# A change to a kernel

A Trainium2 kernel in Tile. Each change is traced through the code before it is run; then its result is given, and at the end why.

## The inputs

From the reference program:

~~~python
D_MODEL = 1024
BATCH = 1
SEQ = 512
DEPTH = 1
N_HEADS = 8
HEAD_DIM = D_MODEL // (2 * N_HEADS)
ATTN_WIDTH = N_HEADS * 2 * HEAD_DIM
ROT_DIM = HEAD_DIM // 4
ROPE_THETA = 500000.0
Q_BLOCK = 128
POOL_WINDOWS = (2, 4, 8, 16)
N_POOL_GROUPS = len(POOL_WINDOWS)
POOL_WIDTH = D_MODEL
POOL_GROUP_DIM = POOL_WIDTH // N_POOL_GROUPS
IN_COLS = POOL_WIDTH + 3 * ATTN_WIDTH + 2 * D_MODEL
N_EXPERTS = 16
EC_CAPACITY_FACTOR = 2
D_FF = ((8 * D_MODEL // 3 + 255) // 256) * 256
RMS_EPS = 1e-6
POS_OFFSET_MAX = 1024
kernel_name = "hybrid_pool_diffattn_ec_moe_encoder"
_drawn_inputs = setup_inputs
def setup_inputs(seed: int = 0) -> dict:
    key = jax.random.key(seed)
    ks = jax.random.split(key, 24)
    f32 = jnp.float32
    nrm = lambda k, shape, fan_in: jax.random.normal(k, shape, f32) * (fan_in ** -0.5)
    x = jax.random.normal(ks[0], (BATCH, SEQ, D_MODEL), f32)
    offsets = jax.random.randint(ks[1], (BATCH, 1), 0, POS_OFFSET_MAX, dtype=jnp.int32)
    positions = offsets + jnp.arange(SEQ, dtype=jnp.int32)[None, :]
    return {
        "x": x,
        "positions": positions,
        "g_mix": 1.0 + 0.02 * jax.random.normal(ks[2], (DEPTH, D_MODEL), f32),
        "w_in": nrm(ks[3], (DEPTH, D_MODEL, IN_COLS), D_MODEL),
        "w_pool_mix": nrm(ks[4], (DEPTH, N_POOL_GROUPS, POOL_GROUP_DIM, POOL_GROUP_DIM), POOL_GROUP_DIM),
        "pool_scale": 1.0 + 0.02 * jax.random.normal(ks[5], (DEPTH, POOL_WIDTH), f32),
        "w_pool_out": nrm(ks[6], (DEPTH, POOL_WIDTH, D_MODEL), POOL_WIDTH),
        "lam_q1": 0.1 * jax.random.normal(ks[7], (DEPTH, HEAD_DIM), f32),
        "lam_k1": 0.1 * jax.random.normal(ks[8], (DEPTH, HEAD_DIM), f32),
        "lam_q2": 0.1 * jax.random.normal(ks[9], (DEPTH, HEAD_DIM), f32),
        "lam_k2": 0.1 * jax.random.normal(ks[10], (DEPTH, HEAD_DIM), f32),
        "g_subln": 1.0 + 0.02 * jax.random.normal(ks[11], (DEPTH, 2 * HEAD_DIM), f32),
        "w_attn_out": nrm(ks[12], (DEPTH, ATTN_WIDTH, D_MODEL), ATTN_WIDTH),
        "w_out": nrm(ks[13], (DEPTH, D_MODEL, D_MODEL), D_MODEL),
        "g_ffn": 1.0 + 0.02 * jax.random.normal(ks[14], (DEPTH, D_MODEL), f32),
        "w_router": nrm(ks[15], (DEPTH, D_MODEL, N_EXPERTS), D_MODEL),
        "w_gate": nrm(ks[16], (DEPTH, N_EXPERTS, D_MODEL, D_FF), D_MODEL),
        "w_up": nrm(ks[17], (DEPTH, N_EXPERTS, D_MODEL, D_FF), D_MODEL),
        "w_down": nrm(ks[18], (DEPTH, N_EXPERTS, D_FF, D_MODEL), D_FF),
        "g_final": 1.0 + 0.02 * jax.random.normal(ks[19], (D_MODEL,), f32),
    }
def setup_inputs(seed=0):
    import zlib
    import numpy as np
    out = dict(_drawn_inputs(seed))
    spreads = {}
    factors = {'g_mix': 2.764,
     'pool_scale': 4.224,
     'lam_k1': 3.179,
     'lam_q2': 6.756,
     'lam_k2': 8.0,
     'g_subln': 4.671,
     'g_ffn': 4.361,
     'g_final': 2.831}
    for name, (base, spread) in spreads.items():
        noise = np.random.default_rng([zlib.crc32(name.encode()), seed]).standard_normal(out[name].shape)
        drawn = base * np.exp(spread * noise) if base else spread * noise
        out[name] = __import__('jax').numpy.asarray(drawn.astype(out[name].dtype))
    for name, factor in factors.items():
        out[name] = (out[name] * factor).astype(out[name].dtype)
    return out
~~~

## The kernel

This version passes the check below. Lines that stand in the diff are not repeated here, as marked.

~~~python
import math
from contextlib import ExitStack
import numpy as np
import concourse.bass as bass
import concourse.tile as tile
from concourse import mybir
from concourse.masks import make_identity
F32 = mybir.dt.float32
F32R = mybir.dt.float32r
I32 = mybir.dt.int32
AF = mybir.ActivationFunctionType
ALU = mybir.AluOpType
AX = mybir.AxisListType
PSUM = bass.MemoryType.PSUM
P = 128
S = 512
D = 1024
KT = D // P
NTT = S // P
NH = 8
HD = 64
F = 2816
FH = F // 2
NF = F // P
NE = 16
CAP = 64
EPS = 1e-6
ROT = 16
LAM_INIT = 0.8 - 0.6 * math.exp(-0.3 * 0)
WINDOWS = (2, 4, 8, 16)
CHUNKS = ((0, 512), (512, 512), (1024, 384))
TWO_PI = 2.0 * math.pi
C1 = 6.28125
# ... lines 34 to 55 stand in the diff
    def split(dst_h, dst_l, src, eng=None, scale=1.0):
        A.activation(dst_h, src, AF.Copy, scale=scale)
        if isinstance(scale, float):
            (eng or V).tensor_tensor(dst_l, src, dst_h.bitcast(F32), op=ALU.subtract)
        else:
            V.scalar_tensor_tensor(dst_l, src, scale, dst_h.bitcast(F32), op0=ALU.mult, op1=ALU.subtract)
    def mm3(ps, lh, ll, rh, rl, first, last):
        T.matmul(ps, lh, rh, start=first, stop=False)
        T.matmul(ps, lh, rl, start=False, stop=False)
# ... lines 65 to 79 stand in the diff
    rbc = p1.tile([P, S], F32, name="rbc")
    rn = p1.tile([P, NTT], F32, name="rn")
# ... lines 82 to 306 stand in the diff
        mg.append(m)
    psA_cm.__exit__(None, None, None)
    p1_cm.__exit__(None, None, None)
# ... lines 310 to 347 stand in the diff
    s2 = ctx.enter_context(pool("s2", side="right"))
    mw = ctx.enter_context(pool("mw", side="right"))
    psM = ctx.enter_context(tc.tile_pool(name="psM", bufs=1, space=PSUM, reuse_waits="tile"))
    def gu():
# ... lines 352 to 368 stand in the diff
        for k in range(KT):
            T.matmul(pl_[:, :NE], xt[:, k], wr[:, k], start=(k == 0), stop=(k == KT - 1))
        V.tensor_reduce(sm[:, 2:3], pl_[:, :NE], axis=AX.X, op=ALU.max)
        V.scalar_tensor_tensor(sm[:, 3:4], sm[:, 2:3], -1.0, rf[:, t:t + 1], op0=ALU.mult, op1=ALU.mult)
        ex = mw.tile([P, NE], F32, name="ex", bufs=2)
# ... lines 374 to 413 stand in the diff
        nslot[0] += 1
        if i < NS1:
            return s1.tile([P, F], F32, name="sl1", bufs=NS1)
        return s2.tile([P, F], F32, name="sl2", bufs=NS2)
# ... lines 418 to 426 stand in the diff
            for k in range(KT):
                w = slot()
                SP.dma_start(w, a[wname][e, k])
                for i, (c0, n) in enumerate(CHUNKS):
# ... lines 431 to 449 stand in the diff
            SP.dma_start(w[:, :2 * D].rearrange("p (f c) -> p f c", f=2), a["w_down"][e, f0 // 2])
# ... lines 451 to 476 stand in the diff
    d = p % HD
    half = ROT // 2
    inv = 500000.0 ** (-np.arange(half) * 2.0 / ROT)
    cv = np.zeros((P, 16), np.float32)
    cv[:, 0] = np.where(d < ROT, inv[d % half], 0)
    cv[:, 1] = np.where(d < half, -2.0, np.where(d < ROT, 2.0, 0.0))
    cv[:, 2] = 1.0
    cv[:, 3:7] = -0.5
    cv[:, 7] = math.pi / 2
    t = np.arange(S)
    border = np.ones((4, 2, PAD), np.float32)
    for g, w in enumerate(WINDOWS):
        cnt = np.clip(t + w // 2, 0, S) - np.clip(t - w // 2, 0, S)
# ... lines 490 to 499 stand in the diff
    def stat(w):
        n = w.shape[1] // P
        return w.reshape(KT, P, n, P).transpose(2, 1, 0, 3).reshape(n, P, D)
    def pk(v):
        return v.reshape(KT, P).T
    return {
        "x": x.reshape(NTT, P, D),
        "xT": x.T.reshape(KT, P, S),
        "positions": i["positions"].reshape(1, S),
        "g_mix": pk(i["g_mix"]),
        "w_c": stat(np.concatenate([w_in[:, :3 * D], w_in[:, 4 * D:]], axis=1)),
        "w_v": w_in[:, 3 * D:4 * D].reshape(2, 4, P, 4, 256).transpose(3, 0, 2, 1, 4).reshape(4, 2, P, D),
        "w_pool_mix": i["w_pool_mix"].reshape(4, 2, P, 256).transpose(0, 2, 1, 3).reshape(4, P, 512),
        "pool_scale": pk(i["pool_scale"]),
        "w_pool_out": stat(i["w_pool_out"].reshape(D, D)),
        "lam_q1": i["lam_q1"].reshape(1, HD),
        "lam_k1": i["lam_k1"].reshape(1, HD),
        "lam_q2": i["lam_q2"].reshape(1, HD),
        "lam_k2": i["lam_k2"].reshape(1, HD),
        "g_subln": i["g_subln"].reshape(P, 1),
        "w_attn_out": stat(i["w_attn_out"].reshape(D, D)),
        "w_out": i["w_out"].reshape(KT, P, D),
        "g_ffn": pk(i["g_ffn"]),
        "w_router": i["w_router"].reshape(KT, P, NE).transpose(1, 0, 2),
        "w_gate": i["w_gate"].reshape(NE, KT, P, F),
        "w_up": i["w_up"].reshape(NE, KT, P, F),
        "w_down": i["w_down"].reshape(NE, NF // 2, 2, P, D).transpose(0, 1, 3, 2, 4),
        "g_final": i["g_final"].reshape(1, D),
    }
def kernel(**inputs):
    import concourse.bacc as _bacc
    from concourse.bass_utils import run_bass_kernel_spmd as _run
    ins = _layout({k: np.asarray(v) for k, v in inputs.items()})
    ins.update(_shape_constants())
    nc = _bacc.Bacc("TRN2", target_bir_lowering=False, num_devices=1)
    arrays, aps = {}, {}
    for name, v in ins.items():
        v = np.ascontiguousarray(v)
        arrays[f"in_{name}_dram"] = v
        aps[name] = nc.dram_tensor(f"in_{name}_dram", v.shape, mybir.dt.from_np(v.dtype), kind="ExternalInput").ap()
    out = nc.dram_tensor("out_0_dram", (NTT, P, D), F32, kind="ExternalOutput").ap()
    with tile.TileContext(nc) as tc:
        block_kernel(tc, aps, out)
    r = _run(nc, [arrays], core_ids=[0])
    return r.results[0]["out_0_dram"].reshape(1, S, D)
~~~

## The check

Each version is built for the chip and then run in the instruction-level simulator with its race detector on. The run must end, and the outputs must be finite and agree with the reference within bounds. A version can fail by a data race, a semaphore race, a deadlock, NaN or inf, wrong values, a read of memory that it has not written, or a refusal by the build. The simulator fills memory that was never written with NaN and refuses most reads of bytes that still belong to an earlier tile. Tile gives a tile its slot at its first write; tiles of one tag take their slots in the order in which the code first writes them, while other ready work may be reordered; a deadlock over slots is found when the kernel is built. The race detector takes semaphore waits and drains, with what follows from them, as order. Queue order serves between TensorE's matmuls and transposes, except in the row-tile case below; on another engine it does not order a compute instruction's write after an earlier compute instruction's read, whatever the distance. It also counts as data races, when nothing orders them, two engines on one PSUM bank and 32-partition quadrant, reads included; two matmuls from different row tiles of one tiling mode into one bank and quadrant; and two Pool instructions in which different Q7 cores both read or both write the same 16 partitions, the cores being counted from each operand's start partition. A wait on an engine's compute instruction covers its earlier compute instructions. Most reads of SBUF or PSUM bytes last written under another tensor's name are refused, padding included.

## Change 1, to the kernel above

~~~diff
--- before.py
+++ after.py
@@ -34,22 +34,21 @@
 C2 = TWO_PI - C1
 MAGIC = 1.5 * 2.0 ** 23
 PAD = 8
+NS1, NS2 = 8, 4
 def block_kernel(tc, a, out):
     nc = tc.nc
     V, A, G, T, SP = nc.vector, nc.scalar, nc.gpsimd, nc.tensor, nc.sync
     ctx = ExitStack()
     def pool(name, bufs=1, **kw):
         return tc.tile_pool(name=name, bufs=bufs, reuse_waits="tile", **kw)
+    def cols(i, n=P):
+        return slice(i * n, (i + 1) * n)
     cst = ctx.enter_context(pool("cst"))
     ident = cst.tile([P, P], F32, name="ident")
-    make_identity(nc, ident)
     cv = cst.tile([P, 16], F32, name="cv")
-    SP.dma_start(cv, a["consts"])
+    gv = cst.tile([P, 2, KT], F32, name="gv")
     invf, sgn2, ones1 = cv[:, 0:1], cv[:, 1:2], cv[:, 2:3]
     neghalf, halfpi = cv[:, 3:7], cv[:, 7:8]
-    gv = cst.tile([P, 3, KT], F32, name="gv")
-    SP.dma_start(gv[:, 0], a["g_mix"])
-    gsl = cst.tile([P, 1], F32, name="gsl")
     def rsqrt(dst, src, tmp, n):
         V.tensor_scalar(tmp, src, 1.0 / n, EPS, op0=ALU.mult, op1=ALU.add)
         G.tensor_tensor(dst, tmp, neghalf[:, 0:dst.shape[-1]], op=ALU.pow)
@@ -65,15 +64,10 @@
         T.matmul(ps, ll, rh, start=False, stop=last)
     wp_cm = pool("wp", side="right")
     wp = wp_cm.__enter__()
-    toggle = [0]
-    def load_w(src, n=D, pool_l=False):
-        raw = wp.tile([P, D], F32, name="wraw", bufs=3)
-        SP.dma_start(raw[:, :n], src)
-        hl = wp.tile([P, 2, D], F32R, name="whl", bufs=3)
-        split(hl[:, 0, :n], hl[:, 1, :n], raw[:, :n], eng=G if pool_l else V)
-        return hl
     p1_cm = pool("p1")
     p1 = p1_cm.__enter__()
+    psA_cm = tc.tile_pool(name="psA", bufs=2, space=PSUM, reuse_waits="tile")
+    psA = psA_cm.__enter__()
     hT = p1.tile([P, 2, KT, S], F32R, name="hT")
     Ct = p1.tile([P, S], F32, name="Ct")
     St = p1.tile([P, S], F32, name="St")
@@ -82,225 +76,355 @@
     nlam = p1.tile([P, 1], F32, name="nlam")
     psc = p1.tile([P, KT], F32, name="psc")
     gs = p1.tile([P, 1], F32, name="gs")
-    psA_cm = tc.tile_pool(name="psA", bufs=2, space=PSUM, reuse_waits="tile")
-    psA = psA_cm.__enter__()
+    msum = p1.tile([P, KT, S], F32, name="msum")
     def bank(tag):
         return psA.tile([P, S], F32, name=tag, tag=tag)
-    w0 = load_w(a["w_c"][0])
+    queue = []
+    loaded = []
+    def load_next():
+        src, n, eng = queue[len(loaded)]
+        raw = wp.tile([P, D], F32, name="wraw", bufs=3)
+        SP.dma_start(raw[:, :n], src)
+        hl = wp.tile([P, 2, D], F32R, name="whl", bufs=3)
+        split(hl[:, 0, :n], hl[:, 1, :n], raw[:, :n], eng=eng)
+        loaded.append(hl)
+    taken = [0]
+    def weights(ahead=2):
+        i = taken[0]
+        taken[0] += 1
+        while len(loaded) <= min(i + ahead, len(queue) - 1):
+            load_next()
+        return loaded[i]
+    def add_w(src, n=D, eng=None):
+        queue.append((src, n, eng))
+    def acc_k(ps, w, xh, xl):
+        for k in range(KT):
+            mm3(ps, w[:, 0, cols(k)], w[:, 1, cols(k)], xh(k), xl(k), k == 0, k == KT - 1)
+            if k % 2 == 1:
+                yield
+    def hmul(ps, w):
+        return acc_k(ps, w, lambda k: hT[:, 0, k], lambda k: hT[:, 1, k])
+    def run(gen):
+        for _ in gen:
+            pass
+    GROUPS = (3, 2, 1, 0)
+    for g in GROUPS:
+        for j in range(2):
+            add_w(a["w_c"][2 * g + j])
+            if g != 3 and j == 1:
+                add_w(a["w_pool_mix"][g + 1], 512)
+    add_w(a["w_c"][8])
+    add_w(a["w_pool_mix"][0], 512)
+    add_w(a["w_c"][16])
+    add_w(a["w_v"][0, 0])
+    add_w(a["w_v"][0, 1])
+    def plan(h):
+        t = []
+        if h + 1 < NH:
+            t += [("q", h + 1), ("k", h + 1)]
+            if h % 2 == 1:
+                t.append(("v", (h + 1) // 2))
+        t += [("pool", 2 * h), ("pool", 2 * h + 1)] if h < 4 else [("ga", h - 4)]
+        if h == NH - 1:
+            t += [("ga", d) for d in range(4, 6)]
+        return t
+    for h in range(NH):
+        for kind, i in plan(h):
+            if kind == "q":
+                add_w(a["w_c"][8 + i], eng=G)
+            elif kind == "k":
+                add_w(a["w_c"][16 + i], eng=G)
+            elif kind == "v":
+                add_w(a["w_v"][i, 0])
+                add_w(a["w_v"][i, 1])
+            elif kind == "pool":
+                add_w(a["w_c"][24 + i], eng=G)
+                add_w(a["w_pool_out"][i])
+            else:
+                add_w(a["w_c"][32 + i])
+    for d in range(KT):
+        if d >= 6:
+            add_w(a["w_c"][32 + d])
+        add_w(a["w_attn_out"][d])
+    for k in range(KT):
+        add_w(a["w_out"][k])
+    mo = {}
+    def mo_tile(key):
+        mo[key] = p1.tile([P, 2, S], F32R, name="mo", bufs=10)
+        return mo[key]
     with pool("st", side="right") as st:
+        load_next()
+        SP.dma_start(gv[:, 0], a["g_mix"])
+        SP.dma_start(cv, a["consts"])
+        w0 = weights(0)
+        sc0 = psA.tile([P, 2, S], F32, name="sc")
         for k in range(KT):
-            xk = st.tile([P, S], F32, name="xk", bufs=4)
+            xk = st.tile([P, S], F32, name="xk", bufs=5)
             SP.dma_start(xk, a["xT"][k])
             split(hT[:, 0, k], hT[:, 1, k], xk, scale=gv[:, 0, k:k + 1])
-        SP.dma_start(psc, a["pool_scale"])
-        SP.dma_start(gsl, a["g_subln"])
-        V.tensor_scalar(psc, psc, 0.5, None, op0=ALU.mult)
-        V.tensor_scalar(gs, gsl, (1.0 - LAM_INIT) * 0.5, None, op0=ALU.mult)
+        load_next()
+        run(hmul(sc0[:, 0], w0))
         ss = st.tile([P, NTT], F32, name="ss")
         sst = st.tile([P, NTT], F32, name="sst")
-        for t in range(NTT):
-            xn = st.tile([P, D], F32, name="xn", bufs=2)
+        xns = []
+        for t in range(NTT):
+            xn = st.tile([P, D], F32, name="xn", bufs=4)
             SP.dma_start(xn, a["x"][t])
+            xns.append(xn)
+        w1 = weights(1)
+        make_identity(nc, ident)
+        for t in range(NTT):
             junk = st.tile([P, D], F32, name="junk", bufs=1)
-            A.activation(junk, xn, AF.Square, accum_out=ss[:, t:t + 1])
+            A.activation(junk, xns[t], AF.Square, accum_out=ss[:, t:t + 1])
         rsqrt(rn, ss, sst, D)
+        run(hmul(sc0[:, 1], w1))
         pr = bank("at")
         for t in range(NTT):
-            T.transpose(pr[:, t * P:(t + 1) * P], rn[:, t:t + 1].to_broadcast([P, P]), ident)
+            T.transpose(pr[:, cols(t)], rn[:, t:t + 1].to_broadcast([P, P]), ident)
         A.copy(rbc, pr)
-        lv = st.tile([P, 4, HD], F32, name="lv")
-        for i, n in enumerate(("lam_q1", "lam_k1", "lam_q2", "lam_k2")):
-            SP.dma_start(lv[:, i], a[n].to_broadcast([P, HD]))
-        lj = st.tile([P, 2, HD], F32, name="lj")
-        ls = st.tile([P, 2], F32, name="ls")
-        V.tensor_tensor(lj[:, 0], lv[:, 0], lv[:, 1], op=ALU.mult)
-        V.tensor_tensor(lj[:, 1], lv[:, 2], lv[:, 3], op=ALU.mult)
-        V.tensor_reduce(ls, lj, axis=AX.X, op=ALU.add)
-        le = st.tile([P, 2], F32, name="le")
-        A.activation(le, ls, AF.Exp)
-        V.scalar_tensor_tensor(nlam, le[:, 1:2], -LAM_INIT, le[:, 0:1], op0=ALU.add, op1=ALU.subtract)
-        pi = st.tile([P, S], I32, name="pi")
-        SP.dma_start(pi, a["positions"].to_broadcast([P, S]))
-        pf = st.tile([P, S], F32, name="pf")
-        V.tensor_copy(pf, pi)
-        ang = st.tile([P, S], F32, name="ang")
-        V.tensor_scalar(ang, pf, invf, None, op0=ALU.mult)
-        nt = st.tile([P, S], F32, name="nt")
-        V.tensor_scalar(nt, ang, 1.0 / TWO_PI, MAGIC, op0=ALU.mult, op1=ALU.add)
-        V.tensor_scalar(nt, nt, -MAGIC, None, op0=ALU.add)
-        V.scalar_tensor_tensor(ang, nt, -C1, ang, op0=ALU.mult, op1=ALU.add)
-        V.scalar_tensor_tensor(ang, nt, -C2, ang, op0=ALU.mult, op1=ALU.add)
-        sh = st.tile([P, S], F32, name="sh")
-        ch = st.tile([P, S], F32, name="ch")
-        A.activation(sh, ang, AF.Sin, scale=0.5)
-        V.scalar_tensor_tensor(ang, ang, -1.0, ang, op0=ALU.mult, op1=ALU.max)
-        A.activation(ch, ang, AF.Sin, scale=-0.5, bias=halfpi)
-        V.scalar_tensor_tensor(St, sh, sgn2, ch, op0=ALU.mult, op1=ALU.mult)
-        V.tensor_tensor(St, St, rbc, op=ALU.mult)
-        V.tensor_tensor(sh, sh, sh, op=ALU.mult)
-        V.tensor_scalar(sh, sh, -2.0, 1.0, op0=ALU.mult, op1=ALU.add)
-        V.tensor_tensor(Ct, sh, rbc, op=ALU.mult)
-    def ctile(w):
-        ps = bank("ip")
-        for k in range(KT):
-            c = slice(k * P, (k + 1) * P)
-            mm3(ps, w[:, 0, c], w[:, 1, c], hT[:, 0, k], hT[:, 1, k], k == 0, k == KT - 1)
-        return ps
-    mix = []
-    with pool("pl", side="right") as pl:
+        pl_cm = pool("pl", side="right")
+        pl = pl_cm.__enter__()
         bd = pl.tile([P, 4, 2, PAD], F32, name="bd")
         SP.dma_start(bd, a["border"])
-        for g, w in enumerate(WINDOWS):
-            pooled = pl.tile([P, 2, 2, S], F32R, name="pooled", bufs=2)
-            wm = load_w(a["w_pool_mix"][g], n=512)
+        SP.dma_start(psc, a["pool_scale"])
+        V.tensor_scalar(psc, psc, 0.5, None, op0=ALU.mult)
+        pooled = {}
+        def windows(g, sc):
+            w = WINDOWS[g]
+            pooled[g] = pl.tile([P, 2, 2, S], F32R, name="pooled", bufs=2)
+            n = S + 2 * PAD
             for j in range(2):
-                ct = 2 * g + j
-                ps = ctile(w0 if ct == 0 else load_w(a["w_c"][ct]))
-                u = pl.tile([P, S + 2 * PAD], F32, name="u", bufs=2)
+                u = pl.tile([P, n], F32, name="u", bufs=2)
                 V.memset(u[:, 0:PAD], 0.0)
                 V.memset(u[:, S + PAD:], 0.0)
-                V.tensor_tensor(u[:, PAD:S + PAD], ps, rbc, op=ALU.mult)
-                n = S + 2 * PAD
-                cur, lo, hi = u, 0, n
-                sh_ = 1
-                first = True
-                while sh_ < w:
-                    nx = pl.tile([P, n], F32, name="sw", bufs=3)
-                    if first:
+                V.tensor_tensor(u[:, PAD:S + PAD], sc[:, j], rbc, op=ALU.mult)
+                cur, lo, hi, d = u, 0, n, 0
+                while (1 << d) < w:
+                    nx = pl.tile([P, n], F32, name="sw", bufs=2)
+                    if d == 0:
                         V.tensor_tensor(nx[:, 1:n], cur[:, 0:n - 1], cur[:, 1:n], op=ALU.add)
-                        lo, hi = 1, n
-                        first = False
+                        lo = 1
                     else:
-                        d = sh_ // 2
-                        V.tensor_tensor(nx[:, lo + d:hi - d], cur[:, lo:hi - 2 * d], cur[:, lo + 2 * d:hi],
+                        q = 1 << (d - 1)
+                        V.tensor_tensor(nx[:, lo + q:hi - q], cur[:, lo:hi - 2 * q], cur[:, lo + 2 * q:hi],
                                         op=ALU.add)
-                        lo, hi = lo + d, hi - d
+                        lo, hi = lo + q, hi - q
                     cur = nx
-                    sh_ *= 2
+                    d += 1
                 for b, o in ((0, PAD), (1, S)):
                     V.tensor_tensor(cur[:, o:o + PAD], cur[:, o:o + PAD], bd[:, g, b], op=ALU.mult)
                 pq = pl.tile([P, S], F32, name="pq", bufs=2)
                 V.scalar_tensor_tensor(pq, cur[:, PAD:S + PAD], 1.0 / w, u[:, PAD:S + PAD],
                                        op0=ALU.mult, op1=ALU.subtract)
-                split(pooled[:, 0, j], pooled[:, 1, j], pq)
+                split(pooled[g][:, 0, j], pooled[g][:, 1, j], pq)
+        def mix(g):
+            wm = weights()
             for c in range(2):
                 ps = bank("ip")
                 for k in range(2):
                     o = slice(k * 256 + c * P, k * 256 + c * P + P)
-                    mm3(ps, wm[:, 0, o], wm[:, 1, o], pooled[:, 0, k], pooled[:, 1, k], k == 0, k == 1)
-                mt = p1.tile([P, 2, S], F32R, name="mo", bufs=10)
+                    mm3(ps, wm[:, 0, o], wm[:, 1, o], pooled[g][:, 0, k], pooled[g][:, 1, k], k == 0, k == 1)
+                mt = mo_tile(("mix", 2 * g + c))
                 split(mt[:, 0], mt[:, 1], ps, scale=psc[:, 2 * g + c:2 * g + c + 1])
-                mix.append(mt)
-    def kproj(w, xs):
-        ps = bank("ip")
-        for k in range(KT):
-            c = slice(k * P, (k + 1) * P)
-            mm3(ps, w[:, 0, c], w[:, 1, c], xs[k][:, 0], xs[k][:, 1], k == 0, k == KT - 1)
-        return ps
-    def gate(ct, pool_):
-        ps = ctile(load_w(a["w_c"][ct]))
-        z = pool_.tile([P, S], F32, name="gz", bufs=1)
-        V.tensor_tensor(z, ps, rbc, op=ALU.mult)
-        A.activation(z, z, AF.Tanh, scale=0.5)
-        return z
-    msum = p1.tile([P, KT, S], F32, name="msum")
-    def pool_out(d):
-        z = gate(24 + d, p1)
-        ps = kproj(load_w(a["w_pool_out"][d]), mix)
-        V.scalar_tensor_tensor(msum[:, d], z, 1.0, ps, op0=ALU.add, op1=ALU.mult)
-    MASK = list(range(8, 16)) + list(range(8)) + list(range(16, 32))
-    oT = []
-    with pool("at", side="right") as at:
-        def rope_proj(ct, tag):
-            ps = ctile(load_w(a["w_c"][ct], pool_l=True))
-            shf = at.tile([P, S], F32, name="shf", bufs=1)
-            V.stream_shuffle(shf, ps, MASK)
-            t1 = at.tile([P, S], F32, name="t1", bufs=1)
-            V.tensor_tensor(t1, ps, Ct, op=ALU.mult)
-            G.tensor_tensor(shf, shf, St, op=ALU.mult)
-            V.tensor_tensor(t1, t1, shf, op=ALU.add)
-            hl = at.tile([P, 2, S], F32R, name=tag, bufs=2)
-            split(hl[:, 0], hl[:, 1], t1)
-            return hl
-        def v_proj(pair):
-            ws = [load_w(a["w_v"][pair, i]) for i in range(2)]
-            vt = at.tile([P, 2, NTT, 256], F32R, name="vt", bufs=2)
+        def tables():
+            SP.dma_start(gs, a["g_subln"])
+            V.tensor_scalar(gs, gs, (1.0 - LAM_INIT) * 0.5, None, op0=ALU.mult)
+            lv = st.tile([P, 4, HD], F32, name="lv")
+            for i, n in enumerate(("lam_q1", "lam_k1", "lam_q2", "lam_k2")):
+                SP.dma_start(lv[:, i], a[n].to_broadcast([P, HD]))
+            lj = st.tile([P, 2, HD], F32, name="lj")
+            ls = st.tile([P, 2], F32, name="ls")
+            V.tensor_tensor(lj[:, 0], lv[:, 0], lv[:, 1], op=ALU.mult)
+            V.tensor_tensor(lj[:, 1], lv[:, 2], lv[:, 3], op=ALU.mult)
+            V.tensor_reduce(ls, lj, axis=AX.X, op=ALU.add)
+            le = st.tile([P, 2], F32, name="le")
+            pi, ang, nt, sh, ch = (st.tile([P, S], F32, name="xk", bufs=5) for _ in range(5))
+            pi = pi.bitcast(I32)
+            SP.dma_start(pi, a["positions"].to_broadcast([P, S]))
+            V.tensor_copy(ang, pi)
+            V.tensor_scalar(ang, ang, invf, None, op0=ALU.mult)
+            V.tensor_scalar(nt, ang, 1.0 / TWO_PI, MAGIC, op0=ALU.mult, op1=ALU.add)
+            V.tensor_scalar(nt, nt, -MAGIC, None, op0=ALU.add)
+            V.scalar_tensor_tensor(ang, nt, -C1, ang, op0=ALU.mult, op1=ALU.add)
+            V.scalar_tensor_tensor(ang, nt, -C2, ang, op0=ALU.mult, op1=ALU.add)
+            A.activation(sh, ang, AF.Sin, scale=0.5)
+            V.scalar_tensor_tensor(ang, ang, -1.0, ang, op0=ALU.mult, op1=ALU.max)
+            A.activation(ch, ang, AF.Sin, scale=-0.5, bias=halfpi)
+            A.activation(le, ls, AF.Exp)
+            V.scalar_tensor_tensor(nlam, le[:, 1:2], -LAM_INIT, le[:, 0:1], op0=ALU.add, op1=ALU.subtract)
+            V.scalar_tensor_tensor(St, sh, sgn2, ch, op0=ALU.mult, op1=ALU.mult)
+            V.tensor_tensor(St, St, rbc, op=ALU.mult)
+            V.tensor_tensor(sh, sh, sh, op=ALU.mult)
+            V.tensor_scalar(sh, sh, -2.0, 1.0, op0=ALU.mult, op1=ALU.add)
+            V.tensor_tensor(Ct, sh, rbc, op=ALU.mult)
+        windows(3, sc0)
+        for g in GROUPS[1:]:
+            sc = psA.tile([P, 2, S], F32, name="sc")
+            for j in range(2):
+                run(hmul(sc[:, j], weights()))
+            windows(g, sc)
+            mix(g + 1)
+            if g == 1:
+                tables()
+        MASK = list(range(8, 16)) + list(range(8)) + list(range(16, 32))
+        at_cm = pool("at", side="right")
+        wq = weights()
+        psq = bank("ip")
+        run(hmul(psq, wq))
+        mix(0)
+        pl_cm.__exit__(None, None, None)
+    at = at_cm.__enter__()
+    def rope(ps, tag):
+        shf = at.tile([P, S], F32, name="shf", bufs=1)
+        V.stream_shuffle(shf, ps, MASK)
+        t1 = at.tile([P, S], F32, name="t1", bufs=1)
+        V.tensor_tensor(t1, ps, Ct, op=ALU.mult)
+        G.tensor_tensor(shf, shf, St, op=ALU.mult)
+        V.tensor_tensor(t1, t1, shf, op=ALU.add)
+        hl = at.tile([P, 2, S], F32R, name=tag, bufs=2)
+        split(hl[:, 0], hl[:, 1], t1)
+        return hl
+    qk, vts, gz = {}, {}, {}
+    def task(kind, i):
+        if kind in ("q", "k"):
+            w = weights()
+            ps = bank("ip")
+            yield from hmul(ps, w)
+            qk[kind, i] = rope(ps, kind)
+        elif kind == "v":
+            ws = (weights(1), weights(1))
+            vt = vts[i] = at.tile([P, 2, NTT, 256], F32R, name="vt", bufs=2)
             for t in range(NTT):
                 ps = bank("ip")
                 for k in range(KT):
-                    w, kk = ws[k // 4], k % 4
-                    c = slice(kk * 256, kk * 256 + 256)
-                    ts_ = slice(t * P, (t + 1) * P)
-                    mm3(ps[:, :256], hT[:, 0, k, ts_], hT[:, 1, k, ts_], w[:, 0, c], w[:, 1, c],
+                    w, c = ws[k // 4], cols(k % 4, 256)
+                    mm3(ps[:, :256], hT[:, 0, k, cols(t)], hT[:, 1, k, cols(t)], w[:, 0, c], w[:, 1, c],
                         k == 0, k == KT - 1)
+                    if k % 4 == 3:
+                        yield
                 split(vt[:, 0, t], vt[:, 1, t], ps[:, :256], scale=rn[:, t:t + 1])
-            return vt
-        def attention(h, q, k, vt):
-            o = at.tile([P, S], F32, name="o", bufs=1)
-            for hf in range(2):
-                aT = at.tile([P, 2, NTT, 256], F32R, name="aT", bufs=2)
-                for qq in range(2):
-                    qs = slice((2 * hf + qq) * P, (2 * hf + qq + 1) * P)
-                    sc = psA.tile([P, 2, S], F32, name="sc")
-                    for m in range(2):
-                        r = slice(m * HD, (m + 1) * HD)
-                        mm3(sc[:, m], q[r, 0, qs], q[r, 1, qs], k[r, 0], k[r, 1], True, True)
-                    sm = at.tile([P, 8], F32, name="sm", bufs=4)
-                    V.tensor_reduce(sm[:, 0:2], sc, axis=AX.X, op=ALU.max)
-                    V.tensor_scalar(sm[:, 2:4], sm[:, 0:2], -0.125, None, op0=ALU.mult)
-                    e = at.tile([P, 2, S], F32, name="e", bufs=2)
-                    for m in range(2):
-                        A.activation(e[:, m], sc[:, m], AF.Exp, bias=sm[:, 2 + m:3 + m], scale=0.125,
-                                     accum_out=sm[:, 4 + m:5 + m])
-                    V.reciprocal(sm[:, 6:8], sm[:, 4:6])
-                    V.tensor_scalar(sm[:, 7:8], sm[:, 7:8], nlam, None, op0=ALU.mult)
-                    V.tensor_scalar(e[:, 1], e[:, 1], sm[:, 7:8], None, op0=ALU.mult)
-                    V.scalar_tensor_tensor(e[:, 0], e[:, 0], sm[:, 6:7], e[:, 1], op0=ALU.mult, op1=ALU.add)
-                    tp = bank("at")
-                    for c in range(NTT):
-                        T.transpose(tp[:, c * P:(c + 1) * P], e[:, 0, c * P:(c + 1) * P], ident)
-                    o_ = slice(qq * P, qq * P + P)
-                    split(aT[:, 0, :, o_], aT[:, 1, :, o_], tp.rearrange("p (c q) -> p c q", c=NTT))
-                po = bank("at")
-                for c in range(NTT):
-                    vs = slice((h % 2) * P, (h % 2) * P + P)
-                    mm3(po[:, :256], vt[:, 0, c, vs], vt[:, 1, c, vs], aT[:, 0, c], aT[:, 1, c],
-                        c == 0, c == NTT - 1)
-                A.copy(o[:, hf * 256:hf * 256 + 256], po[:, :256])
-            o2 = at.tile([P, S], F32, name="o2", bufs=1)
-            A.activation(o2, o, AF.Square)
-            pst = bank("at")
-            for t in range(NTT):
-                T.matmul(pst[:, t:t + 1], o2[:, t * P:(t + 1) * P], ones1, start=True, stop=True)
-            rs = at.tile([P, 2, NTT], F32, name="rs", bufs=2)
-            rsqrt(rs[:, 0], pst[:, 0:NTT], rs[:, 1], P)
-            pr = bank("at")
-            for t in range(NTT):
-                T.transpose(pr[:, t * P:(t + 1) * P], rs[:, 0, t:t + 1].to_broadcast([P, P]), ident)
-            V.scalar_tensor_tensor(o, o, gs, pr, op0=ALU.mult, op1=ALU.mult)
-            ot = p1.tile([P, 2, S], F32R, name="mo", bufs=10)
-            split(ot[:, 0], ot[:, 1], o)
-            oT.append(ot)
-        qk = (rope_proj(8, "q"), rope_proj(16, "k"))
-        vt = v_proj(0)
-        for h in range(NH):
-            nxt = None
-            attention(h, *qk, vt)
-            if h < 4:
-                pool_out(2 * h)
-                pool_out(2 * h + 1)
-            if h + 1 < NH:
-                if h % 2 == 1:
-                    vt = v_proj((h + 1) // 2)
-                qk = (rope_proj(8 + h + 1, "q"), rope_proj(16 + h + 1, "k"))
+        elif kind in ("pool", "ga"):
+            w = weights()
+            ps = bank("ip")
+            yield from hmul(ps, w)
+            z = p1.tile([P, S], F32, name="gz", bufs=5)
+            V.tensor_tensor(z, ps, rbc, op=ALU.mult)
+            A.activation(z, z, AF.Tanh, scale=0.5)
+            if kind == "ga":
+                gz[i] = z
+                return
+            w = weights()
+            ps = bank("ip")
+            yield from acc_k(ps, w, lambda k: mo["mix", k][:, 0], lambda k: mo["mix", k][:, 1])
+            V.scalar_tensor_tensor(msum[:, i], z, 1.0, ps, op0=ALU.add, op1=ALU.mult)
+    UNITS = {"q": 4, "k": 4, "v": 8, "pool": 8, "ga": 4}
+    def chain(tasks):
+        for kind, i in tasks:
+            yield from task(kind, i)
+    qk["q", 0] = rope(psq, "q")
+    run(task("k", 0))
+    run(task("v", 0))
+    def scores(h, qt):
+        q, k = qk["q", h], qk["k", h]
+        sc = psA.tile([P, 2, S], F32, name="sc")
+        for lq, lk in ((0, 0), (0, 1), (1, 0)):
+            for m in range(2):
+                r = cols(m, HD)
+                T.matmul(sc[:, m], q[r, lq, cols(qt)], k[r, lk], start=(lq + lk == 0), stop=(lq == 1))
+        sm = at.tile([P, 8], F32, name="sm", bufs=4)
+        V.tensor_reduce(sm[:, 0:2], sc, axis=AX.X, op=ALU.max)
+        V.tensor_scalar(sm[:, 2:4], sm[:, 0:2], -0.125, None, op0=ALU.mult)
+        e = at.tile([P, 2, S], F32, name="e", bufs=2)
+        for m in range(2):
+            A.activation(e[:, m], sc[:, m], AF.Exp, bias=sm[:, 2 + m:3 + m], scale=0.125,
+                         accum_out=sm[:, 4 + m:5 + m])
+        V.reciprocal(sm[:, 6:8], sm[:, 4:6])
+        V.tensor_scalar(sm[:, 7:8], sm[:, 7:8], nlam, None, op0=ALU.mult)
+        V.tensor_scalar(e[:, 1], e[:, 1], sm[:, 7:8], None, op0=ALU.mult)
+        V.scalar_tensor_tensor(e[:, 0], e[:, 0], sm[:, 6:7], e[:, 1], op0=ALU.mult, op1=ALU.add)
+        return e
+    def transposes(e, aT, qq):
+        tp = bank("at")
+        for c in range(NTT):
+            T.transpose(tp[:, cols(c)], e[:, 0, cols(c)], ident)
+        split(aT[:, 0, :, cols(qq)], aT[:, 1, :, cols(qq)], tp.rearrange("p (c q) -> p c q", c=NTT))
+    def values(h, aT, o, hf):
+        vt = vts[h // 2]
+        po = bank("at")
+        for c in range(NTT):
+            vs = cols(h % 2)
+            mm3(po[:, :256], vt[:, 0, c, vs], vt[:, 1, c, vs], aT[:, 0, c], aT[:, 1, c], c == 0, c == NTT - 1)
+        A.copy(o[:, cols(hf, 256)], po[:, :256])
+    def subln_stats(o):
+        o2 = at.tile([P, S], F32, name="o2", bufs=1)
+        A.activation(o2, o, AF.Square)
+        pst = bank("at")
+        for t in range(NTT):
+            T.matmul(pst[:, t:t + 1], o2[:, cols(t)], ones1, start=True, stop=True)
+        rs = at.tile([P, 2, NTT], F32, name="rs", bufs=2)
+        rsqrt(rs[:, 0], pst[:, 0:NTT], rs[:, 1], P)
+        return rs
+    def subln(h, o, rs):
+        pr = bank("at")
+        for t in range(NTT):
+            T.transpose(pr[:, cols(t)], rs[:, 0, t:t + 1].to_broadcast([P, P]), ident)
+        V.scalar_tensor_tensor(o, o, gs, pr, op0=ALU.mult, op1=ALU.mult)
+        ot = mo_tile(("o", h))
+        split(ot[:, 0], ot[:, 1], o)
+    prev = None
+    for h in range(NH):
+        tasks = plan(h)
+        units = sum(UNITS[k] for k, _ in tasks)
+        gen = chain(tasks)
+        state = [0, 0]
+        def fill():
+            state[0] += 1
+            want = (units * state[0] + 8) // 9
+            while state[1] < want:
+                state[1] += 1
+                if next(gen, 0) == 0:
+                    break
+        o = at.tile([P, S], F32, name="o", bufs=2)
+        aTs = [at.tile([P, 2, NTT, 256], F32R, name="aT", bufs=2) for _ in range(2)]
+        e0 = scores(h, 0)
+        fill()
+        if prev:
+            rs = subln_stats(prev[1])
+        e1 = scores(h, 1)
+        fill()
+        transposes(e0, aTs[0], 0)
+        fill()
+        if prev:
+            subln(*prev, rs)
+        e2 = scores(h, 2)
+        fill()
+        transposes(e1, aTs[0], 1)
+        fill()
+        e3 = scores(h, 3)
+        values(h, aTs[0], o, 0)
+        fill()
+        transposes(e2, aTs[1], 0)
+        fill()
+        transposes(e3, aTs[1], 1)
+        fill()
+        values(h, aTs[1], o, 1)
+        fill()
+        run(gen)
+        prev = (h, o)
+    rs = subln_stats(prev[1])
+    run(task("ga", 6))
+    subln(*prev, rs)
+    run(task("ga", 7))
+    at_cm.__exit__(None, None, None)
     mg_cm = pool("mg", side="right")
     mgp = mg_cm.__enter__()
     mg = []
     for d in range(KT):
-        z = gate(32 + d, p1)
-        ps = kproj(load_w(a["w_attn_out"][d]), oT)
+        w = weights()
+        ps = bank("ip")
+        run(acc_k(ps, w, lambda k: mo["o", k][:, 0], lambda k: mo["o", k][:, 1]))
         t1 = mgp.tile([P, S], F32, name="mt", bufs=2)
-        V.scalar_tensor_tensor(t1, z, 1.0, ps, op0=ALU.add, op1=ALU.mult)
+        V.scalar_tensor_tensor(t1, gz[d], 1.0, ps, op0=ALU.add, op1=ALU.mult)
         V.tensor_tensor(t1, t1, msum[:, d], op=ALU.add)
         m = mgp.tile([P, 2, S], F32R, name=f"m{d}")
         split(m[:, 0], m[:, 1], t1)
@@ -310,38 +434,36 @@
     po_ = ctx.enter_context(pool("post"))
     x1 = po_.tile([P, NTT, D], F32, name="x1")
     acc = po_.tile([P, NTT, D], F32, name="acc")
-    before = po_.tile([P, NTT, S], F32, name="before")
+    tie = po_.tile([P, P], F32, name="tie")
     slots = po_.tile([P, 2 * CAP], F32, name="slots")
     wr = po_.tile([P, KT, NE], F32, name="wr")
     aff = po_.tile([P, NTT, NE], F32, name="aff")
     rf = po_.tile([P, NTT], F32, name="rf")
     for t in range(NTT):
         SP.dma_start(acc[:, t], a["x"][t])
-    SP.dma_start(before, a["before"])
+    SP.dma_start(tie, a["tie"])
     SP.dma_start(slots, a["slots"])
     SP.dma_start(wr, a["w_router"])
     SP.dma_start(gv[:, 1], a["g_ffn"])
-    NS1, NS2 = 7, 4
     s1 = ctx.enter_context(pool("s1"))
     with tc.tile_pool(name="psW", bufs=1, space=PSUM, reuse_waits="tile") as psW:
         pw = [[psW.tile([P, S], F32, name=f"pw{t}{n}") for n in range(2)] for t in range(NTT)]
         last = []
         for k in range(KT):
-            w = load_w(a["w_out"][k])
+            w = weights()
             if k < KT - 2:
                 todo = [(t, k, w) for t in range(NTT)]
             else:
                 last.append(w)
                 todo = [(t, KT - 2 + j, last[j]) for t in range(NTT) for j in range(2)] if k == KT - 1 else []
             for t, kk, ww in todo:
-                ts_ = slice(t * P, (t + 1) * P)
                 for n in range(2):
-                    c = slice(n * S, (n + 1) * S)
-                    mm3(pw[t][n], mg[kk][:, 0, ts_], mg[kk][:, 1, ts_], ww[:, 0, c], ww[:, 1, c],
+                    c = cols(n, S)
+                    mm3(pw[t][n], mg[kk][:, 0, cols(t)], mg[kk][:, 1, cols(t)], ww[:, 0, c], ww[:, 1, c],
                         kk == 0, kk == KT - 1)
                 if kk == KT - 1:
                     for n in range(2):
-                        c = slice(n * S, (n + 1) * S)
+                        c = cols(n, S)
                         V.tensor_tensor(x1[:, t, c], pw[t][n], acc[:, t, c], op=ALU.add)
     mg_cm.__exit__(None, None, None)
     wp_cm.__exit__(None, None, None)
@@ -352,17 +474,28 @@
         return psM.tile([P, S], F32, name="gu", bufs=6)
     def mx():
         return psM.tile([P, S], F32, name="mx", bufs=2)
+    def act_tile():
+        return mw.tile([P, FH], F32, name="act", bufs=1)
+    def tr_tile():
+        return mw.tile([P, FH // P, P], F32, name="hT2", bufs=1)
+    cmp_ = mw.tile([P, S], F32, name="cmp")
+    def count(dst, src, thr, op):
+        V.tensor_scalar(cmp_[:, :src.shape[-1]], src, thr, None, op0=op, op1=ALU.add, accum_out=dst)
+    def ties(dst, src, thr):
+        V.scalar_tensor_tensor(cmp_[:, :P], src, thr, tie, op0=ALU.is_equal, op1=ALU.mult, accum_out=dst)
+    def col(e, t):
+        return aff[:, t, e:e + 1]
+    pb0 = mx()
+    rk0 = mw.tile([P, NTT, 5], F32, name="rk0")
     for t in range(NTT):
-        sq = mw.tile([P, D], F32, name="sq")
         sm = mw.tile([P, 8], F32, name="smr", bufs=2)
-        A.activation(sq, x1[:, t], AF.Square, accum_out=sm[:, 0:1])
+        A.activation(act_tile()[:, :D], x1[:, t], AF.Square, accum_out=sm[:, 0:1])
         rsqrt(rf[:, t:t + 1], sm[:, 0:1], sm[:, 1:2], D)
-        xt = mw.tile([P, KT, P], F32, name="xt", bufs=2)
+        xt = tr_tile()
         for hf in range(2):
             pt = gu()
             for j in range(4):
-                k = 4 * hf + j
-                T.transpose(pt[:, j * P:(j + 1) * P], x1[:, t, k * P:(k + 1) * P], ident)
+                T.transpose(pt[:, cols(j)], x1[:, t, cols(4 * hf + j)], ident)
             V.tensor_tensor(xt[:, 4 * hf:4 * hf + 4], pt.rearrange("p (k t) -> p k t", k=4),
                             gv[:, 1, 4 * hf:4 * hf + 4].unsqueeze(2).to_broadcast([P, 4, P]), op=ALU.mult)
         pl_ = gu()
@@ -374,40 +507,51 @@
         A.activation(ex, pl_[:, :NE], AF.Exp, bias=sm[:, 3:4], scale=rf[:, t:t + 1], accum_out=sm[:, 4:5])
         V.reciprocal(sm[:, 5:6], sm[:, 4:5])
         V.tensor_scalar(aff[:, t], ex, sm[:, 5:6], None, op0=ALU.mult)
-    def route(e):
+        T.transpose(pb0[:, cols(t)], col(0, t).to_broadcast([P, P]), ident)
+        for i in range(t):
+            count(rk0[:, i, t:t + 1], pb0[:, cols(t)], col(0, i), ALU.is_gt)
+            count(rk0[:, t, i:i + 1], pb0[:, cols(i)], col(0, t), ALU.is_ge)
+        count(rk0[:, t, t:t + 1], pb0[:, cols(t)], col(0, t), ALU.is_gt)
+        ties(rk0[:, t, 4:5], pb0[:, cols(t)], col(0, t))
+    def rank(e):
         pb = mx()
         for t in range(NTT):
-            T.transpose(pb[:, t * P:(t + 1) * P], aff[:, t, e:e + 1].to_broadcast([P, P]), ident)
-        rk = mw.tile([P, 3, NTT], F32, name="rk", bufs=2)
-        for t in range(NTT):
-            j1 = mw.tile([P, S], F32, name="j1", bufs=1)
-            V.tensor_scalar(j1, pb, aff[:, t, e:e + 1], None, op0=ALU.is_gt, op1=ALU.add,
-                            accum_out=rk[:, 0, t:t + 1])
-            j2 = mw.tile([P, S], F32, name="j1", bufs=1)
-            V.scalar_tensor_tensor(j2, pb, aff[:, t, e:e + 1], before[:, t], op0=ALU.is_equal, op1=ALU.mult,
-                                   accum_out=rk[:, 1, t:t + 1])
-        V.tensor_tensor(rk[:, 2], rk[:, 0], rk[:, 1], op=ALU.add)
+            T.transpose(pb[:, cols(t)], col(e, t).to_broadcast([P, P]), ident)
+        rk = mw.tile([P, NTT, 5], F32, name="rk", bufs=2)
+        V.memset(rk, 0.0)
+        for t in range(NTT):
+            if t:
+                count(rk[:, t, 0:1], pb[:, :t * P], col(e, t), ALU.is_ge)
+            count(rk[:, t, 1:2], pb[:, t * P:], col(e, t), ALU.is_gt)
+            ties(rk[:, t, 2:3], pb[:, cols(t)], col(e, t))
+        return rk
+    def route(e, rk):
+        r = mw.tile([P, NTT], F32, name="r", bufs=2)
+        V.tensor_reduce(r, rk, axis=AX.X, op=ALU.add)
         gm = mw.tile([P, NTT, CAP], F32, name="gm", bufs=1)
         ga = mw.tile([P, NTT, 2 * CAP], F32, name="ga", bufs=1)
         for t in range(NTT):
-            V.tensor_scalar(gm[:, t], slots[:, :CAP], rk[:, 2, t:t + 1], rf[:, t:t + 1],
+            V.tensor_scalar(gm[:, t], slots[:, :CAP], r[:, t:t + 1], rf[:, t:t + 1],
                             op0=ALU.is_equal, op1=ALU.mult)
-            V.tensor_scalar(ga[:, t], slots, rk[:, 2, t:t + 1], aff[:, t, e:e + 1],
-                            op0=ALU.is_equal, op1=ALU.mult)
+        for t in range(NTT):
+            V.tensor_scalar(ga[:, t], slots, r[:, t:t + 1], col(e, t), op0=ALU.is_equal, op1=ALU.mult)
+        xs = mw.tile([P, KT, CAP], F32, name="xs", bufs=2)
         px = mx()
-        for k in range(KT):
-            for t in range(NTT):
-                T.matmul(px[:, k * CAP:(k + 1) * CAP], x1[:, t, k * P:(k + 1) * P], gm[:, t],
-                         start=(t == 0), stop=(t == NTT - 1))
-        xs = mw.tile([P, KT, CAP], F32, name="xs", bufs=2)
-        V.tensor_tensor(xs, px.rearrange("p (k s) -> p k s", k=KT),
-                        gv[:, 1].unsqueeze(2).to_broadcast([P, KT, CAP]), op=ALU.mult)
+        for hf in range(2):
+            hs = slice(4 * hf, 4 * hf + 4)
+            for k in range(4 * hf, 4 * hf + 4):
+                for t in range(NTT):
+                    T.matmul(px[:, cols(k, CAP)], x1[:, t, cols(k)], gm[:, t], start=(t == 0), stop=(t == NTT - 1))
+            V.tensor_tensor(xs[:, hs], px[:, cols(hf, 256)].rearrange("p (k s) -> p k s", k=4),
+                            gv[:, 1, hs].unsqueeze(2).to_broadcast([P, 4, CAP]), op=ALU.mult)
+        return xs, ga
+    def route_v(ga):
         pv = mx()
         for t in range(NTT):
-            T.transpose(pv[:, t * P:(t + 1) * P], ga[:, t], ident)
+            T.transpose(pv[:, cols(t)], ga[:, t], ident)
         vv = mw.tile([P, S], F32, name="vv", bufs=2)
         V.tensor_copy(vv, pv)
-        return xs, vv
+        return vv
     nslot = [0]
     def slot():
         i = nslot[0] % (NS1 + NS2)
@@ -418,9 +562,9 @@
     def colpair(ps, n, lhsT, r0, r1, first, last):
         T.matmul(ps[0:CAP, :n], lhsT, r0, start=first, stop=last)
         T.matmul(ps[CAP:, :n], lhsT, r1, start=first, stop=last)
-    cur = route(0)
+    cur = route(0, rk0)
     for e in range(NE):
-        xs, vv = cur
+        xs, ga = cur
         proj = []
         for wname in ("w_gate", "w_up"):
             ps = [gu() for _ in CHUNKS]
@@ -431,19 +575,20 @@
                     colpair(ps[i], n, xs[:, k], w[:, c0:c0 + n], w[:, FH + c0:FH + c0 + n],
                             k == 0, k == KT - 1)
             proj.append(ps)
-        if e + 1 < NE:
-            cur = route(e + 1)
-        act = mw.tile([P, FH], F32, name="act", bufs=1)
+        vv = route_v(ga)
+        act = act_tile()
         for i, (c0, n) in enumerate(CHUNKS):
             A.activation(act[:, c0:c0 + n], proj[0][i][:, :n], AF.Silu)
             V.tensor_tensor(act[:, c0:c0 + n], act[:, c0:c0 + n], proj[1][i][:, :n], op=ALU.mult)
-        hT2 = mw.tile([P, FH // P, P], F32, name="hT2", bufs=1)
+        hT2 = tr_tile()
         for j0 in range(0, FH // P, 4):
             n = min(4, FH // P - j0)
             pt = mx()
             for j in range(n):
-                T.transpose(pt[:, j * P:(j + 1) * P], act[:, (j0 + j) * P:(j0 + j + 1) * P], ident)
+                T.transpose(pt[:, cols(j)], act[:, cols(j0 + j)], ident)
             A.copy(hT2[:, j0:j0 + n], pt[:, :n * P].rearrange("p (j q) -> p j q", j=n))
+        if e + 1 < NE:
+            cur = route(e + 1, rank(e + 1))
         pd = mx()
         for f0 in range(0, NF, 2):
             w = slot()
@@ -451,26 +596,26 @@
             for j in range(2):
                 f = f0 + j
                 half, ft = divmod(f, FH // P)
-                colpair(pd, S, hT2[:, ft, half * CAP:(half + 1) * CAP],
+                colpair(pd, S, hT2[:, ft, cols(half, CAP)],
                         w[:, j * D:j * D + S], w[:, j * D + S:(j + 1) * D], f == 0, f == NF - 1)
         y = mw.tile([P, S], F32, name="y", bufs=1)
         A.copy(y, pd)
         for t in range(NTT):
             for n in range(2):
-                pc = mx()
-                r = slice(n * CAP, (n + 1) * CAP)
-                T.matmul(pc, vv[r, t * P:(t + 1) * P], y[r], start=True, stop=True)
-                c = slice(n * S, (n + 1) * S)
+                pc = mx() if e + 1 < NE else gu()
+                r = cols(n, CAP)
+                T.matmul(pc, vv[r, cols(t)], y[r], start=True, stop=True)
+                c = cols(n, S)
                 V.tensor_tensor(acc[:, t, c], (x1 if e == 0 else acc)[:, t, c], pc, op=ALU.add)
-    gf = mw.tile([P, D], F32, name="gf")
-    SP.dma_start(gf, a["g_final"].to_broadcast([P, D]))
-    fs = mw.tile([P, 3, NTT], F32, name="fs")
-    for t in range(NTT):
-        sq = mw.tile([P, D], F32, name="sq")
-        A.activation(sq, acc[:, t], AF.Square, accum_out=fs[:, 0, t:t + 1])
-        rsqrt(fs[:, 2, t:t + 1], fs[:, 0, t:t + 1], fs[:, 1, t:t + 1], D)
-        V.scalar_tensor_tensor(acc[:, t], acc[:, t], fs[:, 2, t:t + 1], gf, op0=ALU.mult, op1=ALU.mult)
-        SP.dma_start(out[t], acc[:, t])
+            if e == NE - 1:
+                if t == 0:
+                    gf = slot()[:, :D]
+                    SP.dma_start(gf, a["g_final"].to_broadcast([P, D]))
+                    fs = mw.tile([P, 3, NTT], F32, name="fs")
+                A.activation(x1[:, t], acc[:, t], AF.Square, accum_out=fs[:, 0, t:t + 1])
+                rsqrt(fs[:, 2, t:t + 1], fs[:, 0, t:t + 1], fs[:, 1, t:t + 1], D)
+                V.scalar_tensor_tensor(acc[:, t], acc[:, t], fs[:, 2, t:t + 1], gf, op0=ALU.mult, op1=ALU.mult)
+                SP.dma_start(out[t], acc[:, t])
     ctx.close()
 def _shape_constants():
     p = np.arange(P)
@@ -490,10 +635,9 @@
         r = np.float32(w) / cnt.astype(np.float32)
         border[g, 0], border[g, 1] = r[:PAD], r[S - PAD:]
     border = np.broadcast_to(border, (P,) + border.shape).copy()
-    tok = np.arange(NTT)[None, :, None] * P + p[:, None, None]
-    before = (t[None, None, :] < tok).astype(np.float32)
+    tie = (p[None, :] < p[:, None]).astype(np.float32)
     slots = np.broadcast_to(np.concatenate([np.arange(CAP)] * 2).astype(np.float32), (P, 2 * CAP)).copy()
-    return {"consts": cv, "border": border, "before": before, "slots": slots}
+    return {"consts": cv, "border": border, "tie": tie, "slots": slots}
 def _layout(i):
     x = i["x"].reshape(S, D)
     w_in = i["w_in"].reshape(D, -1)
~~~

### Trace

1. The diff in order.
 - Constants: `NS1, NS2 = 8, 4`; `cols`; `gv` becomes [P,2,KT]; `gsl` is dropped.
 - `load_w` becomes a queue (`add_w`, `load_next`, `weights`), tags `wraw` and `whl`, 3 slots each.
 - `psA` opens earlier; `msum` moves up; `xk` gets 5 slots and `xn` 4.
 - The pooling stage becomes `windows` on tag `sc` and `mix` on tag `ip`, in group order 3,2,1,0.
 - `tables` reuses tag `xk`.
 - Attention is split into `scores`, `transposes`, `values` and `subln`, with generator tasks between them; `o` gets 2 slots.
 - `gz` gets 5 slots in `p1`, and gates 0..7 go into the dict `gz`.
 - The merge loop reads `gz[d]`.
 - Routing: `tie`, `cmp_`, `rk0`, `rank`, `route`, `route_v`; shared `act` and `hT2`; the final norm moves inside expert 15; `before` is replaced by `tie` in the constants.

2. Head of the queue. Pushed: c6, c7, c4, c5, mix3, c2, c3, mix2, c0, c1, mix1, c8, mix0, c16, v00, v01. Taken: `w0`=c6, `w1`=c7; g=2 takes c4, c5, then `mix(3)`; g=1 takes c2, c3, mix2; g=0 takes c0, c1, mix1; `wq`=c8; `mix(0)`; `task("k", 0)`=c16; `v` takes two. Every take meets its own source.

3. Windows. For w=16: d=0 gives lo=1, hi=528; q=1, 2, 4 give lo=2, 4, 8 and hi=527, 525, 521. The read 8..520 is inside, and for w=2 lo=1 is inside too. `sw` with 2 slots holds only `cur` and `nx`. `bd` is loaded before use.

4. `tables`: pi, ang, nt, sh, ch are first written in that order. `pi` is written through its int32 view by the DMA and read by `V.tensor_copy(ang, pi)`. The five slots were last held by `xk` tiles read by `split`, so they come free. `gs` is loaded and scaled in place.

5. Do the two row tiles in `scores` collide? m=0 uses partitions 0..63 into `sc[:, 0]`, m=1 uses 64..127 into `sc[:, 1]`. Each half is 512 fp32, one 2 KiB bank, so the row tiles are on different banks. Start is set only at (0,0), stop at (1,0): one group per bank, with no foreign clear between. PSUM use: `ip` 2, `at` 2, `sc` 2x2, eight banks in all.

6. Space while `at` is open, in bytes.
 - cst: 512+64+64=640.
 - p1: hT 32768, three tables 6144, msum 16384, mo 40960, gz 10240, four small tiles 128: 106624.
 - wp: 12288+24576=36864.
 - at: shf and t1 4096, q and k 16384, vt 16384, aT 16384, sm 128, e 8192, o 4096, o2 2048, rs 64: 67776.
 - Sum 211904, against about 208 KiB usable by the Trainium skill's SBUF page. It fits by about 900.
 - With st (32384) and pl (29184) instead of at, the sum is 205696.

7. Tag `mo`, 10 slots. Eight mix tiles plus o0 and o1 fill it; o2, from `subln` in h=3, needs mix0 back. The last reader of mix0 is task `pool 7` in the same head. Does that reader need o2? It needs `ip`, weights and a `gz` slot, none of which waits on the split of o2. Head 3's `o` takes head 1's slot, already read. No cycle, since other ready work may pass.

8. Tag `gz`, 5 slots. In heads 0..3 each pool task's z is read by its own `scalar_tensor_tensor` and comes free. The gates differ: `if kind == "ga": gz[i] = z; return`. The only reader of that z is `V.scalar_tensor_tensor(t1, gz[d], 1.0, ps, ...)` in the merge loop. `plan` gives ga0, ga1, ga2 to heads 4, 5, 6 and ga3, ga4, ga5 to head 7; ga6 and ga7 are run after the heads and before the merge loop. Eight z tiles are therefore live together, in five slots.

9. Can reordering save this?
 - z0..z4 fill the slots. z5's first write, `V.tensor_tensor(z, ps, rbc, ...)`, waits for z0's release, which waits for merge d=0.
 - Merge d=0 needs `ps = bank("ip")`, and `ip` tiles are first written in code order: ..., ga5, ga6, ga7, merge 0. There are 2 slots.
 - ga5's bank is freed only by its read into z5, which is blocked. ga6 takes the other bank and its z6 is blocked as well. ga7's bank needs ga5's, and merge 0 comes behind ga7.
 - So z5 waits on merge 0, merge 0 on ga7's bank, and ga7's bank on z5: a cycle on every schedule. The build finds it.

10. Does the tail of the queue agree? After the plans the pushes are attn_out0..5, c38, attn_out6, c39, attn_out7. The takes are ga6, ga7, then merge 0..7. So ga6 would take `w_attn_out[0]` and ga7 `w_attn_out[1]`, and merge 0 would take attn_out2. Were the slots sufficient, the values would be wrong; this sits behind the cycle.

11. Routing. For t=0..3, `rk0[:, i, t]`, `rk0[:, t, i]`, `rk0[:, t, t]` and `rk0[:, t, 4]` fill all 20 columns: strictly greater for later blocks, greater-or-equal for earlier ones, ties by `tie[p, c] = c < p`. `rank` clears `rk` first, so unused columns are zero. The rank equals the old one. `pb0` holds one `mx` slot until its last count, and the loop asks for no other `mx`.

12. Late space: cst and post about 35.3 KB, s1 90112, with wp and mg 73728: about 199 KB. Later s2 45056 and mw about 27 KB stand in place of wp and mg. Both fit. Slots: 27 per expert, 432 in all, so `gf` takes index 0 of s1, already read by then. The last expert's `pc` uses `gu`, whose projections are already consumed. `x1` as scratch at e=15 follows its last use, which was in routing.

13. Weighing. The slot cycle on `gz` with `ip` is certain and is met at build time, ahead of the weight-order fault, which would only show as values. The narrow margin of about 900 bytes leaves a small chance of a space refusal instead. The forecast is a deadlock found by the build.

Verdict before the run: it deadlocks (chance of passing: 2 in 100).

### Result

The version deadlocked.

~~~text
DeadlockException: Deadlock detected!
Tile gz_3619 (needed by I-3620, InstTensorTensor from kernel.py::311) is waiting for a slot of tag 'gz' (without tag= or offset=, a tile's tag is its name) of pool 'p1' (bufs=5); all of that tag's slots are held by gz_2741, gz_3117, gz_3374, gz_3487, gz_3565.
Tile ip_3679 (needed by I-3680, InstMatmult from kernel.py::62) is waiting for a slot of tag 'ip' (without tag= or offset=, a tile's tag is its name) of pool 'psA' (bufs=2); all of that tag's slots are held by ip_3573, ip_3637.
Tile whl_3713 (needed by I-3714, InstActivation from kernel.py::56) is waiting for a slot of tag 'whl' (without tag= or offset=, a tile's tag is its name) of pool 'wp' (bufs=3); all of that tag's slots are held by whl_3570, whl_3634, whl_3676.
Tile wraw_3819 (needed by I-3820, InstDMACopy from kernel.py::87) is waiting for a slot of tag 'wraw' (without tag= or offset=, a tile's tag is its name) of pool 'wp' (bufs=3); all of that tag's slots are held by wraw_3711, wraw_3747, wraw_3783.
If the tiles on a line above must be live at the same time, raise bufs= for their tag or give some of them another tag.
  line 685, in kernel: with tile.TileContext(nc) as tc:
~~~

## Trying a fix

Steps 8 and 9 found it: gz_3619 is the z of ga5; gz_2741 to gz_3565 hold ga0 to ga4; ip_3573 and ip_3637 block ip_3679. The repair seats ga4 to ga7 in two free `mo` slots and mends step 10's weight order.

~~~diff
--- before.py
+++ after.py
@@ -146,4 +146,5 @@
         if d >= 6:
             add_w(a["w_c"][32 + d])
+    for d in range(KT):
         add_w(a["w_attn_out"][d])
     for k in range(KT):
@@ -308,5 +309,10 @@
             ps = bank("ip")
             yield from hmul(ps, w)
-            z = p1.tile([P, S], F32, name="gz", bufs=5)
+            if kind == "ga" and i >= 4:
+                if i % 2 == 0:
+                    mo["gz", i // 2] = p1.tile([P, 2, S], F32, name="mo", bufs=10)
+                z = mo["gz", i // 2][:, i % 2]
+            else:
+                z = p1.tile([P, S], F32, name="gz", bufs=5)
             V.tensor_tensor(z, ps, rbc, op=ALU.mult)
             A.activation(z, z, AF.Tanh, scale=0.5)
~~~

Only ga0 to ga3 stay in `gz`. After head 3 the mix tiles are read, so tag `mo` ends with eight o tiles and two gate pairs: exactly ten slots, with no byte added to the 211904. The queue now hands c38 and c39 to ga6 and ga7 and attn_out0 to merge 0. The remaining risk is a tag shared by F32 and F32R tiles, or a fault in routing that the deadlock hid; both look small. Chance of passing: 84 in 100.

The patched version passed the check.

The run confirms that the patched version builds and agrees with the reference in the simulator; it was not run on a chip. It does not test the slot hunk or the queue hunk alone. The patch cures the fault and keeps all eight gates ahead of the merge loop. It gives up the independence of tag `mo`: the first write of `("o", 7)` now comes behind gate 6's.

## Why change 1 failed

A tile waits until its tag has a free slot, as the message says. With five slots, gate 5's first write waits for merge 0's read of gate 0. Tiles of tag `ip` are first written in code order, and gates 5 and 6 hold both of its slots, so neither gate 7 nor merge 0 behind it gets a bank. Before the change, `z = gate(32 + d, p1)` stood inside the merge loop and was read there at once, so one slot was enough.

The second rule is that `weights()` hands out tiles in the order of `add_w`, whoever asks. Before, each `load_w` named its own source.

On a chip. The build stops while the instructions are being ordered, so no program exists and nothing reaches a chip.

The trace in hindsight. Steps 8 and 9 decided it; the message confirms the five holders, gate 5's wait and the `ip` part of the cycle. Step 12's "about 35.3 KB" recounts to 35232 bytes, which changes nothing.

Step 10's second fault is real in the code, but no run met it by itself. In the patched version the pushes c38, c39, attn_out 0 to 7 match the takes, and the outputs agree.

Step 6's 211904 bytes recount correctly, and the patch leaves them as they are. The patched version was built with them, so the space is enough.

To carry over. When a change computes tiles ahead of the loop that reads them, count how many are live before the first reader runs and compare that with `bufs`, following any other tag, in PSUM or SBUF, whose write order puts the blocked work ahead of that reader. Where weights come from a shared queue, also match its pushes to its takes in order.
